# A change to a kernel

A Trainium2 kernel in raw Bass. Each change is traced through the code before it is run; then its result is given, and at the end why.

## The inputs

From the reference program:

~~~python
D_MODEL = 1024
BATCH = 1
SEQ = 512
DEPTH = 2
EPS = 1e-6
N_EVEN = (DEPTH + 1) // 2
N_ODD = DEPTH // 2
A_WIDTH = D_MODEL // 2
A_GROUPS = 8
CONV_A_WIDTH = 31
B_WIDTH = D_MODEL // 2
B_HEADS = 4
B_HEAD_DIM = B_WIDTH // B_HEADS
CHUNK = 128
EVEN_IN = 2 * A_WIDTH + 2 * B_WIDTH
EVEN_MIX = A_WIDTH + B_WIDTH
C_WIDTH = D_MODEL
CONV_C_WIDTH = 3
ODD_IN = 3 * C_WIDTH
PEER_HEADS = 8
N_KEYS = 128
N_EXPERTS = N_KEYS * N_KEYS
D_KEY = 256
D_KEY_HALF = D_KEY // 2
PEER_TOPK = 16
PEER_CHUNK = 128
kernel_name = "hybrid_conv_gmlp_shortconv_peer_adaln"
_drawn_inputs = setup_inputs
def setup_inputs(seed: int = 0) -> dict:
    key = jax.random.key(seed)
    ks = jax.random.split(key, 32)
    f32 = jnp.float32
    nrm = lambda k, shape, s: jax.random.normal(k, shape, f32) * s
    D = D_MODEL
    return {
        "x": nrm(ks[0], (BATCH, SEQ, D), 1.0),
        "c": nrm(ks[1], (BATCH, D), 1.0),
        "mod_w": nrm(ks[2], (DEPTH, D, 6 * D), 0.5 * D ** -0.5),
        "mod_b": nrm(ks[3], (DEPTH, 6 * D), 0.02),
        "norm1_g": 1.0 + nrm(ks[4], (DEPTH, D), 0.02),
        "norm2_g": 1.0 + nrm(ks[5], (DEPTH, D), 0.02),
        "ev_w_in": nrm(ks[6], (N_EVEN, D, EVEN_IN), D ** -0.5),
        "ev_conv_w": nrm(ks[7], (N_EVEN, CONV_A_WIDTH, A_WIDTH), CONV_A_WIDTH ** -0.5),
        "ev_conv_b": nrm(ks[8], (N_EVEN, A_WIDTH), 0.02),
        "ev_cln_g": 1.0 + nrm(ks[9], (N_EVEN, A_WIDTH), 0.02),
        "ev_cln_b": nrm(ks[10], (N_EVEN, A_WIDTH), 0.02),
        "ev_gln_g": 1.0 + nrm(ks[11], (N_EVEN, B_WIDTH), 0.02),
        "ev_gln_b": nrm(ks[12], (N_EVEN, B_WIDTH), 0.02),
        "ev_ws": nrm(ks[13], (N_EVEN, B_HEADS, CHUNK, CHUNK), CHUNK ** -0.5),
        "ev_bs": nrm(ks[14], (N_EVEN, B_HEADS, CHUNK), 0.02),
        "ev_w_out": nrm(ks[15], (N_EVEN, EVEN_MIX, D), EVEN_MIX ** -0.5),
        "od_w_in": nrm(ks[16], (N_ODD, D, ODD_IN), D ** -0.5),
        "od_conv_w": nrm(ks[17], (N_ODD, CONV_C_WIDTH, C_WIDTH), CONV_C_WIDTH ** -0.5),
        "od_w_out": nrm(ks[18], (N_ODD, C_WIDTH, D), C_WIDTH ** -0.5),
        "pk_wq": nrm(ks[19], (DEPTH, D, PEER_HEADS * D_KEY), D ** -0.5),
        "pk_subkeys": nrm(ks[20], (DEPTH, 2, N_KEYS, D_KEY_HALF), D_KEY_HALF ** -0.5),
        "pk_u": nrm(ks[21], (DEPTH, N_EXPERTS, D), D ** -0.5),
        "pk_v": nrm(ks[22], (DEPTH, N_EXPERTS, D), 1.0),
        "final_g": 1.0 + nrm(ks[23], (D,), 0.02),
    }
def setup_inputs(seed=0):
    import zlib
    import numpy as np
    out = dict(_drawn_inputs(seed))
    spreads = {}
    factors = {'ev_cln_g': 3.003,
     'ev_cln_b': 3.17,
     'ev_gln_g': 3.475,
     'ev_gln_b': 3.734,
     'ev_bs': 3.338,
     'final_g': 2.901}
    for name, (base, spread) in spreads.items():
        noise = np.random.default_rng([zlib.crc32(name.encode()), seed]).standard_normal(out[name].shape)
        drawn = base * np.exp(spread * noise) if base else spread * noise
        out[name] = __import__('jax').numpy.asarray(drawn.astype(out[name].dtype))
    for name, factor in factors.items():
        out[name] = (out[name] * factor).astype(out[name].dtype)
    return out
~~~

## The kernel

This version passes the check below. Parts that the changes do not touch are left out, as marked.

~~~python
from contextlib import ExitStack
import numpy as np
import concourse.bass as bass
from concourse import mybir
F32 = mybir.dt.float32
F32R = mybir.dt.float32r
BF16 = mybir.dt.bfloat16
U32 = mybir.dt.uint32
I32 = mybir.dt.int32
ALU = mybir.AluOpType
ACT = mybir.ActivationFunctionType
AX_X = mybir.AxisListType.X
P = 128
D = 1024
KC = D // P
T = 512
EPS = 1e-6
AC = 512 // P
TAPS = 31
HEADS = 8
TOPK = 16
# ... lines 22 to 28 stand in the diff
EVAC = {}
_g = _b = 0
for _name, _n, _banked in [("ev_in", EV_IN, 1), ("ev_out", EV_OUT, 1), ("q0", Q_TILES, 1), ("u0", EXPERT_TILES, 1),
                           ("v0", EXPERT_TILES, 0), ("od_in", OD_IN, 1), ("od_out", OD_OUT, 1), ("q1", Q_TILES, 1),
                           ("u1", EXPERT_TILES, 1), ("v1", EXPERT_TILES, 0)]:
    BASE[_name], EVAC[_name] = _g, _b
    _g += _n
# ... lines 36 to 42 stand in the diff
TAIL_TILES = EXPERT_TILES - TB * TILES_PER_BLOCK - T // GROUP
ROWS = [(a, TOPK // (a + 1)) for a in range(TOPK // 2)]
OFFS = np.cumsum([0] + [n for _, n in ROWS]).tolist()
# ... lines 46 to 58 stand in the diff
        def sem(name):
            return ctx.enter_context(nc.semaphore(name))
        ps = [ctx.enter_context(nc.psum_tensor(f"bank{i}", [P, 512], F32)) for i in range(8)]
        x = sb("x", [P, KC, T])
        h_hi = sb("h_hi", [P, KC, T], F32R)
        h_lo = sb("h_lo", [P, KC, T], F32R)
        w_raw = sb("w_raw", [P, RING, D])
# ... lines 66 to 69 left out
        oh_j = sb("oh_j", [P, 2, GROUP, 3, NK], BF16)
# ... lines 71 to 88 left out
        i_f = sb("i_f", [P, HEADS * TOPK])
        j_f = sb("j_f", [P, HEADS * TOPK])
        gate = sb("gate", [P, HEADS, TOPK])
# ... lines 92 to 98 stand in the diff
        bs = sb("bs", [P, AC, P])
        ones = sb("ones", [P, P])
        ident = sb("ident", [P, P])
# ... lines 102 to 104 left out
        def part(at, *dims):
            n = int(np.prod(dims))
            v = shared[:, at:at + n]
            if len(dims) == 2:
                return v.rearrange("p (a b) -> p a b", a=dims[0])
            if len(dims) == 3:
                return v.rearrange("p (a b c) -> p a b c", a=dims[0], b=dims[1])
            return v
        sq = part(0, KC, T)
        PAD = TAPS - 1
        z = part(0, 4, T)
        a_pad = part(2048, AC, T + PAD + 2)
        conv = part(4224, AC, T)
        v_c = part(6272, AC, T)
        u_c = part(8320, AC, T)
        v_tok = part(10368, AC, T)
        ln_sq = part(12416, AC, T)
# ... lines 122 to 127 stand in the diff
        pick = part(4096, TOPK, NCAND)
        scores = part(8192, TB, 2 * HEADS, NK)
# ... lines 130 to 142 stand in the diff
                 "oh_ready g_mm g_ev p_ready ph_ready pl_ready z_free").split()
        S = {n: sem(n) for n in names}
        def col(name, i):
            return cols[:, COLS[name] + i:COLS[name] + i + 1]
# ... lines 147 to 177 stand in the diff
                    for s in range(RING):
                        load(i, s)
                def load_products(j4, s):
                    sp.dma_start(act_ring[:, s, :], act_dram[j4 * RING + s]).then_inc(act_ld[s], 16)
                    sp.dma_start(g_ring[:, s, :].rearrange("p (b t) -> p b t", t=HALF),
                                 gate_dram[:, :, j4 * RING + s, :].rearrange("b p t -> p b t")
# ... lines 184 to 200 stand in the diff
                sp.dma_start(out[:, k, :], sq[:, k, :]).then_inc(S["stored"], 16)
            sp.wait_ge(S["stored"], 16 * KC)
        @block.gpsimd
        def _(pool):
            nc.gpsimd.memset(ones[:], 1.0)
            nc.gpsimd.iota(iota_i[:], [[1, P]], base=0, channel_multiplier=0)
            nc.gpsimd.memset(ident[:], 0.0).then_inc(S["pool_chain"], 1)
# ... lines 208 to 214 stand in the diff
                for s in range(RING):
                    pool.wait_ge(S["hi_ready"], i * RING + s + 1)
                    nc.gpsimd.tensor_tensor(w_lo[:, s % 2, :], w_raw[:, s, :], w_hi[:, s % 2, :].bitcast(F32),
                                            ALU.subtract).then_inc(S["lo_ready"], 1)
        @block.scalar
        def _(act):
            chain = [0]
            def link(ins):
                chain[0] += 1
                ins.then_inc(S["act_chain"], 1)
# ... lines 225 to 231 stand in the diff
            def evacuate(grp, s, dst, func, bank, **kw):
                act.wait_ge(S["tile_done"], grp * RING + s + 1)
                nc.scalar.activation(dst, ps[bank][:], func, **kw).then_inc(S["evac"], 1)
# ... lines 235 to 244 stand in the diff
                    return
                for k in range(KC):
                    act.wait_ge(S["t_ready"], n * KC + k + 1)
                    nc.scalar.activation(h_hi[:, k, :], sq[:, k, :], ACT.Identity, bias=shift(k)
                                         ).then_inc(S["hh_ready"], 1)
            def ln_act(m, src, finish):
                act.wait_ge(S["ln_t"], 2 * m + 1)
                for c in range(AC):
                    ins = nc.scalar.activation(ln_sq[:, c, :], src[:, c, :], ACT.Square)
                ins.then_inc(S["ln_sqd"], 1)
                act.wait_ge(S["ln_var"], m + 1)
                nc.scalar.activation(stat[:, 1, :], stat[:, 0, :], ACT.Sqrt).then_inc(S["ln_sd"], 1)
# ... lines 257 to 267 stand in the diff
                    step(base + i, q[:, i, :], ACT.Copy)
                for grp in range(TB * 4):
# ... lines 270 to 274 left out
                def expert_step(grp, s):
                    rounds = grp + l * EXPERT_TILES // RING
                    if not (isinstance(grp, int) and grp == 0 and l == 0):
                        act.wait_ge(act_st[s], rounds * 16)
                    evacuate(grp + first, s, act_ring[:, s, :], ACT.Gelu, s % 2)
                    make_hi(grp + first, s + 2)
                    act.wait_ge(S["evac"], EVAC[f"u{l}"] + grp * RING + s + 1)
                    act.dma_start(act_dram[grp * RING + s], act_ring[:, s, :]).then_inc(act_st[s], 16)
# ... lines 283 to 295 left out
                at = TB * per
                with act.Fori(0, TB) as b:
                    for half in range(2):
                        act.wait_ge(g_st[half], b * 16 + (l * TB + 1) * 16)
                        with act.Fori(0, HALF // GROUP // RING) as r:
                            for s in range(RING):
                                expert_step(b * 4 + half * 2 + r + at, s)
                                for w in range(2):
                                    act.wait_ge(S["g_mm"], b * 32 + r * 8 + (l * 2 * T // GROUP + half * 16 + 2 * s + w + 1))
                                    nc.scalar.copy(
                                        gate_st[:, half, :, bass.ds(r * (RING * GROUP) + (s * GROUP + 4 * w), 4)]
                                        .rearrange("p j t -> p t j"),
                                        ps[2 + w][:].rearrange("p (t j) -> p t j", t=4)).then_inc(S["g_ev"], 1)
                        act.wait_ge(S["g_ev"], b * 32 + (l * 2 * T // GROUP + half * 16 + 16 + 2))
                        act.dma_start(gate_dram[b * 2 + half], gate_st[:, half, :, :]).then_inc(g_st[half], 16)
# ... lines 311 to 315 left out
                def prod_hi(grp, s, head=False):
                    grp, s = grp + s // RING, s % RING
                    act.wait_ge(S["p_ready"], grp * RING + (l * EXPERT_TILES + s + 1))
                    if not head:
                        act.wait_ge(S["tile_done"], (grp + first) * RING + s - 1)
                    nc.scalar.activation(h_hi[:, s % 2, :], prod[:, s % 2, :], ACT.Copy).then_inc(S["ph_ready"], 1)
                prod_hi(0, 0, True)
                last = EXPERT_TILES // RING - 1
# ... lines 324 to 327 left out
                for s in range(RING):
                    if s < RING - 1:
# ... lines 330 to 344 stand in the diff
                step(2 * c, z[:, 2 * (c % 2), :], ACT.Copy)
                step(2 * c + 1, z[:, 2 * (c % 2) + 1, :], ACT.Sigmoid)
# ... lines 347 to 350 left out
            def finish_v():
# ... lines 352 to 354 left out
                for c in range(AC):
                    act.wait_ge(S["v_tr"], c + 1)
                    nc.scalar.copy(v_tok[:, c, :], ps[2 + c % 2][:]).then_inc(S["v_tok_ready"], 1)
            def finish_a():
# ... lines 359 to 361 left out
                for c in range(AC):
                    nc.scalar.activation(h_hi[:, c, :], conv[:, c, :], ACT.Copy).then_inc(S["hh_ready"], 1)
                for c in range(AC):
                    act.wait_ge(S["bout"], c + 1)
# ... lines 366 to 371 stand in the diff
            norm_act(2, lambda k: modc(1, 0, k))
            for c in range(KC):
# ... lines 374 to 379 left out
            for c in range(KC):
                act.wait_ge(S["z_free"], c + 1)
                nc.scalar.activation(h_hi[:, c, :], y_c[:, c, :], ACT.Copy).then_inc(S["hh_ready"], 1)
# ... lines 383 to 387 left out
        def _(dve):
            chain = [0]
            def link(ins, plus=0):
                chain[0] += 1
                ins.then_inc(S["dve_chain"], 1)
                dve.wait_ge(S["dve_chain"], plus + chain[0])
# ... lines 394 to 400 left out
            def norm_dve(n, gain_col, shift):
                dve.wait_ge(S["ssum"], n + 1)
# ... lines 403 to 425 stand in the diff
                dve.wait_ge(S["ln_sd"], m + 1)
                inverse_root()
                for c in range(AC):
                    ins = V.scalar_tensor_tensor(out=src[:, c, :], in0=src[:, c, :], scalar=col(gain_name, c),
                                                 in1=stat[:, 2, :], op0=ALU.mult, op1=ALU.mult)
                ins.then_inc(S["ln_t"], 1)
# ... lines 432 to 438 stand in the diff
                with dve.Fori(0, TB) as b:
                    plus = b * LINKS
# ... lines 441 to 508 left out
                    V.tensor_tensor(gate[:], gate[:], gate_z[:].unsqueeze(2).to_broadcast([P, HEADS, TOPK]),
                                    ALU.mult).then_inc(S["tr_read"], 1)
# ... lines 511 to 537 left out
                def gated(grp, s, head=False):
                    grp, s = grp + s // RING, s % RING
                    dve.wait_ge(act_ld[s], grp * 16 + (l * EXPERT_TILES // RING + 1) * 16)
                    dve.wait_ge(g_ld[s], grp * 16 + (l * EXPERT_TILES // RING + 1) * 16)
                    if not head:
                        dve.wait_ge(S["pl_ready"], grp * RING + (l * EXPERT_TILES + s - 1))
                    V.tensor_tensor(prod[:, s % 2, :], act_ring[:, s, :], g_ring[:, s, :], ALU.mult
                                    ).then_inc(S["p_ready"], 1)
                def prod_lo(grp, s):
                    dve.wait_ge(S["ph_ready"], grp * RING + (l * EXPERT_TILES + s + 1))
                    V.tensor_tensor(h_lo[:, s % 2, :], prod[:, s % 2, :], h_hi[:, s % 2, :].bitcast(F32),
                                    ALU.subtract).then_inc(S["pl_ready"], 1)
# ... lines 550 to 605 stand in the diff
                                ps[6 + c % 2][:].rearrange("p (n t) -> p n t", t=P),
                                bs[:, c:c + 1, :].to_broadcast([P, T // P, P]), ALU.add).then_inc(S["mixed_read"], 1)
                dve.wait_ge(S["mixed_read"], c + 1)
                V.tensor_tensor(u_c[:, c, :], u_c[:, c, :], z[:, c % 2, :], ALU.mult).then_inc(S["bout"], 1)
            for c in range(KC):
                dve.wait_ge(S["hh_ready"], KC + c + 1)
                src = conv[:, c, :] if c < AC else u_c[:, c - AC, :]
                V.tensor_tensor(h_lo[:, c, :], src, h_hi[:, c, :].bitcast(F32), ALU.subtract
                                ).then_inc(S["hl_ready"], 1)
# ... lines 615 to 620 stand in the diff
            for c in range(KC):
                m = c % 2
                dve.wait_ge(S["evac"], EVAC["od_in"] + 3 * c + 3)
# ... lines 624 to 629 left out
                V.tensor_tensor(y_c[:, c, :], y_c[:, c, :], zc[:, 2, :], ALU.mult).then_inc(S["z_free"], 1)
            dve.wait_ge(S["z_free"], KC)
            for c in range(KC):
                dve.wait_ge(S["hh_ready"], 3 * KC + KC + c + 1)
                V.tensor_tensor(h_lo[:, c, :], y_c[:, c, :], h_hi[:, c, :].bitcast(F32), ALU.subtract
                                ).then_inc(S["hl_ready"], 1)
# ... lines 636 to 640 left out
        def _(pe):
            MM = nc.tensor.matmul
# ... lines 643 to 649 stand in the diff
                o = ps[s % 2][:]
# ... lines 651 to 687 stand in the diff
                    if grp >= 2:
                        pe.wait_ge(S["sc_ev"], l * TB * 4 + grp - 1)
# ... lines 690 to 694 left out
                first, banked = BASE[f"u{l}"] // RING, EVAC[f"u{l}"]
# ... lines 696 to 705 left out
                at = TB * per
# ... lines 707 to 718 left out
                at += T // GROUP // RING
                with pe.Fori(0, EXPERT_TILES // RING - at) as i:
# ... lines 721 to 728 stand in the diff
                    pe.wait_ge(S["pl_ready"], grp * RING + (l * EXPERT_TILES + s + 1))
# ... lines 730 to 738 stand in the diff
                    accumulate(0, s, s == 0, False)
                with pe.Fori(1, last) as i:
                    for s in range(RING):
# ... lines 742 to 761 stand in the diff
                    pe.wait_ge(S["v_tok_ready"], c - 1)
                for n in range(T // P):
# ... lines 764 to 770 stand in the diff
                    pe.wait_ge(S["mixed_read"], c - 1)
                for n in range(T // P):
# ... lines 773 to 792 stand in the diff
    import concourse.bacc as bacc
    from concourse.bass_utils import run_bass_kernel_spmd
    a = {n: np.asarray(v) for n, v in inputs.items()}
    def tiles(w, order=None):
        t = w.reshape(KC, P, -1, P).transpose(2, 1, 0, 3)
        return t if order is None else t[order]
# ... lines 799 to 810 left out
    stream = np.empty((TILES, P, D), a["x"].dtype)
    at = 0
    for p in parts:
# ... lines 814 to 820 stand in the diff
        columns(a["c"]), columns(a["mod_b"]), columns(a["norm1_g"]), columns(a["norm2_g"]),
        a["ev_conv_w"][0].reshape(TAPS, AC, P).transpose(2, 1, 0).reshape(P, AC * TAPS),
        columns(a["ev_conv_b"]), columns(a["ev_cln_g"]), columns(a["ev_cln_b"]), columns(a["ev_gln_g"]),
        columns(a["ev_gln_b"]), a["od_conv_w"][0].reshape(3, KC, P).transpose(2, 1, 0).reshape(P, 3 * KC),
# ... lines 825 to 831 stand in the diff
        "ws_in": a["ev_ws"][0].transpose(2, 0, 1),
        "bs_in": np.broadcast_to(a["ev_bs"][0][None], (P, AC, P)),
# ... lines 834 to 839 left out
    act_dram = nc.dram_tensor("act_dram", [EXPERT_TILES, P, T], F32).ap()
    gate_dram = nc.dram_tensor("gate_dram", [T // HALF, P, NK, HALF], F32).ap()
    build(nc, out=out, act_dram=act_dram, gate_dram=gate_dram, **args)
# ... lines 843 to 845 left out
~~~

## The check

Each version is built for the chip and then run in the instruction-level simulator with its race detector on. The run must end, and the outputs must be finite and agree with the reference within bounds. A version can fail by a data race, a semaphore race, a deadlock, NaN or inf, wrong values, a read of memory that it has not written, or a refusal by the build. The simulator fills memory that was never written with NaN and refuses most reads of bytes that still belong to an earlier tile.

## Change 1, to the kernel above

~~~diff
--- before.py
+++ after.py
@@ -22,7 +22,12 @@
 NK = 128
 TB = T // P
 LOWEST = -3.0e38
-MOD_TILES = 2 * 6 * KC
+MOD = 2 * 6 * KC
+MOD_A = 2 * KC
+MOD_B = 4 * KC
+MOD_C = 6 * KC
+MOD_B_RING = 3
+MOD_C_ROUNDS = MOD_C // 2
 EV_IN, EV_OUT, OD_IN, OD_OUT = 16, KC, 3 * KC, KC
 Q_TILES, EXPERT_TILES = 2 * HEADS, NK
 BASE = {}
@@ -36,7 +41,7 @@
     _b += _n * _banked
 TILES = _g
 RING = 4
-assert all(b % RING == 0 for b in BASE.values()) and MOD_TILES % RING == 0
+assert all(b % RING == 0 for b in BASE.values()) and MOD_A % RING == 0
 TILES_PER_BLOCK = 12
 GROUP = 8
 HALF = 64
@@ -46,13 +51,13 @@
 NCAND = OFFS[-1] + TOPK // 2
 COLS = {}
 _c = 0
-for _name, _n in [("c", KC), ("mod_b", MOD_TILES), ("norm1_g", 2 * KC), ("norm2_g", 2 * KC), ("conv_w", AC * TAPS),
+for _name, _n in [("c", KC), ("mod_b", MOD), ("norm1_g", 2 * KC), ("norm2_g", 2 * KC), ("conv_w", AC * TAPS),
                   ("conv_b", AC), ("cln_g", AC), ("cln_b", AC), ("gln_g", AC), ("gln_b", AC),
                   ("od_conv_w", 3 * KC), ("final_g", KC)]:
     COLS[_name] = _c
     _c += _n
 NCOLS = _c
-def build(nc, stream, mod_stream, x_in, cols_in, sk_in, ws_in, bs_in, out, act_dram, gate_dram):
+def build(nc, stream, mod_rows, mod_cols, x_in, c_in, cols_in, sk_in, ws_in, bs_in, out, act_dram, gate_dram):
     with ExitStack() as ctx:
         def sb(name, shape, dt=F32):
             return ctx.enter_context(nc.sbuf_tensor(name, shape, dt))
@@ -92,7 +97,8 @@
         gate_z = sb("gate_z", [P, HEADS])
         cols = sb("cols", [P, NCOLS])
         c_act = sb("c_act", [P, KC])
-        mod = sb("mod", [P, MOD_TILES])
+        c_row = sb("c_row", [P, D])
+        mod = sb("mod", [P, MOD])
         gain = sb("gain", [P, 4, KC])
         sk = sb("sk", [P, 2, 2, NK])
         ws = sb("ws", [P, AC, P])
@@ -122,6 +128,7 @@
         zc = part(0, 4, T)
         m_pad = part(2048, 2, T + 4)
         y_c = part(4096, KC, T)
+        y_slot = part(12416, 2, T)
         q = part(0, Q_TILES, T)
         work = part(0, 2 * HEADS, NK)
         work2 = part(2048, 2 * HEADS, NK)
@@ -130,13 +137,17 @@
         gate_st = part(0, 2, NK, HALF)
         g_ring = part(0, RING, T)
         prod = part(2048, 2, T)
+        mod_c_ring = part(4096, 2, D)
+        mod_b_ring = oh_j[:].rearrange("p a b c d -> p (a b c d)").bitcast(F32).rearrange("p (a b) -> p a b", b=D)
         stat = act_ring
         ld = [sem(f"ld{i}") for i in range(RING)]
         act_st = [sem(f"act_st{i}") for i in range(RING)]
         act_ld = [sem(f"act_ld{i}") for i in range(RING)]
         g_ld = [sem(f"g_ld{i}") for i in range(RING)]
+        mod_b_ld = [sem(f"mod_b_ld{i}") for i in range(MOD_B_RING)]
+        mod_c_ld = [sem(f"mod_c_ld{i}") for i in range(2)]
         g_st = [sem(f"g_st{i}") for i in range(2)]
-        names = ("inputs consts mod_done c_ready mod_ready hi_ready lo_ready tile_done evac hh_ready hl_ready "
+        names = ("inputs c_in consts mod_a_done mod_b_done mod_c_done c_ready mod_ready hi_ready lo_ready tile_done evac hh_ready hl_ready "
                  "x_ready sq_ready ssum var_ready sd_ready t_ready glu_done act_chain dve_chain pool_chain "
                  "ln_mm ln_sqd ln_var ln_sd ln_t ln_out v_tr v_tok_ready mixed mixed_read bout "
                  "top_step out_ready stored sc_mm sc_ev topk exp_in exp_out tr_mm tr_read "
@@ -147,31 +158,38 @@
         def modc(l, which, k):
             i = l * 6 * KC + which * KC + k
             return mod[:, i:i + 1]
+        def out_bank(k):
+            return ps[(k + 5) % 8][:]
         block = ctx.enter_context(nc.Block())
         @block.sync
         def _(sp):
-            sp.dma_start(cols[:], cols_in).then_inc(S["inputs"], 16)
-            sp.dma_start(sk[:], sk_in).then_inc(S["inputs"], 16)
-            sp.dma_start(ws[:], ws_in).then_inc(S["inputs"], 16)
-            sp.dma_start(bs[:], bs_in).then_inc(S["inputs"], 16)
-            sp.dma_start(x[:], x_in).then_inc(S["inputs"], 16)
-            def load_mod(grp, s, wait):
+            sp.dma_start(c_row[:], c_in).then_inc(S["c_in"], 16)
+            def load_mod_a(grp, s, wait):
                 if wait:
-                    sp.wait_ge(S["mod_done"], grp * RING + s - RING + 1)
-                sp.dma_start(w_raw[:, s, :], mod_stream[grp * RING + s]).then_inc(ld[s], 16)
+                    sp.wait_ge(S["mod_a_done"], grp * RING + s - RING + 1)
+                sp.dma_start(w_raw[:, s, :], mod_rows[grp * RING + s]).then_inc(ld[s], 16)
             for s in range(RING):
-                load_mod(0, s, False)
-            with sp.Fori(1, MOD_TILES // RING) as i:
-                for s in range(RING):
-                    load_mod(i, s, True)
+                load_mod_a(0, s, False)
+            with sp.Fori(1, MOD_A // RING) as i:
+                for s in range(RING):
+                    load_mod_a(i, s, True)
             def load(grp, s):
                 sp.wait_ge(S["hi_ready"], grp * RING + s - RING + 1)
                 sp.wait_ge(S["lo_ready"], grp * RING + s - RING + 1)
                 sp.dma_start(w_raw[:, s, :], stream[grp * RING + s]).then_inc(ld[s], 16)
             for s in range(RING):
-                sp.wait_ge(S["mod_done"], MOD_TILES - RING + s + 1)
+                sp.wait_ge(S["mod_a_done"], MOD_A - RING + s + 1)
                 sp.dma_start(w_raw[:, s, :], stream[s]).then_inc(ld[s], 16)
-            at = 1
+            at = BASE["ev_out"] // RING + 1
+            with sp.Fori(1, at) as i:
+                for s in range(RING):
+                    load(i, s)
+            for s in range(MOD_B_RING):
+                sp.dma_start(mod_b_ring[:, s, :], mod_cols[s]).then_inc(mod_b_ld[s], 16)
+            for m in range(MOD_B_RING, MOD_B):
+                s = m % MOD_B_RING
+                sp.wait_ge(S["mod_b_done"], m - MOD_B_RING + 1)
+                sp.dma_start(mod_b_ring[:, s, :], mod_cols[m]).then_inc(mod_b_ld[s], 16)
             for l in range(2):
                 first = BASE[f"v{l}"] // RING
                 with sp.Fori(at, first) as i:
@@ -184,17 +202,29 @@
                                  ).then_inc(g_ld[s], 16)
                 for s in range(RING):
                     load(first, s)
-                for r in range(RING):
-                    sp.wait_ge(act_st[r], 16 * (l + 1) * EXPERT_TILES // RING)
                 for r in range(2):
                     sp.wait_ge(g_st[r], 16 * ((l + 1) * T // HALF // 2 + 1))
                 for s in range(RING):
+                    sp.wait_ge(act_st[s], 16 * (l + 1) * EXPERT_TILES // RING)
                     load_products(0, s)
-                with sp.Fori(1, EXPERT_TILES // RING) as i:
+                def expert_loads(i):
                     for s in range(RING):
                         load(i + first, s)
                         sp.wait_ge(S["p_ready"], i * RING + (l * EXPERT_TILES + s - RING + 1))
                         load_products(i, s)
+                rounds = 0
+                if l == 0:
+                    rounds = MOD_C_ROUNDS
+                    for s in range(2):
+                        sp.dma_start(mod_c_ring[:, s, :], mod_rows[MOD_A + s]).then_inc(mod_c_ld[s], 16)
+                    with sp.Fori(1, rounds) as i:
+                        expert_loads(i)
+                        for s in range(2):
+                            sp.wait_ge(S["mod_c_done"], i * 2 + s - 1)
+                            sp.dma_start(mod_c_ring[:, s, :], mod_rows[i * 2 + (MOD_A + s)]
+                                         ).then_inc(mod_c_ld[s], 16)
+                with sp.Fori(max(rounds, 1), EXPERT_TILES // RING) as i:
+                    expert_loads(i)
                 at = first + EXPERT_TILES // RING
             for k in range(KC):
                 sp.wait_ge(S["out_ready"], k + 1)
@@ -208,7 +238,7 @@
             pool.wait_ge(S["pool_chain"], 1)
             nc.gpsimd.affine_select(out=ident[:], in_=ident[:], compare_op=ALU.not_equal, fill=1.0, base=0,
                                     pattern=[[-1, P]], channel_multiplier=1)
-            pool.wait_ge(S["inputs"], 80)
+            pool.wait_ge(S["inputs"], 16 * N_INPUTS)
             nc.gpsimd.affine_select(out=ws[:], in_=ws[:], compare_op=ALU.is_ge, fill=0.0, base=0,
                                     pattern=[[0, AC], [1, P]], channel_multiplier=-1).then_inc(S["consts"], 1)
             with pool.Fori(0, TILES // RING) as i:
@@ -225,7 +255,7 @@
                 act.wait_ge(S["act_chain"], chain[0])
             def make_hi(grp, s, first=False):
                 grp, s = grp + s // RING, s % RING
-                act.wait_ge(ld[s], (grp + MOD_TILES // RING) * 16 + 16)
+                act.wait_ge(ld[s], (grp + MOD_A // RING) * 16 + 16)
                 if not first:
                     act.wait_ge(S["tile_done"], grp * RING + s - 1)
                 nc.scalar.activation(w_hi[:, s % 2, :], w_raw[:, s, :], ACT.Copy).then_inc(S["hi_ready"], 1)
@@ -235,10 +265,14 @@
             def step(g, dst, func, **kw):
                 evacuate(g // RING, g % RING, dst, func, g % 2, **kw)
                 make_hi(g // RING, g % RING + 2)
+            def square(k):
+                nc.scalar.activation(sq[:, k, :], x[:, k, :], ACT.Square).then_inc(S["sq_ready"], 1)
             def norm_act(n, shift):
-                act.wait_ge(S["x_ready"], XR[n])
-                for k in range(KC):
-                    nc.scalar.activation(sq[:, k, :], x[:, k, :], ACT.Square).then_inc(S["sq_ready"], 1)
+                if n not in RESIDUAL:
+                    for k in range(KC):
+                        if n:
+                            act.wait_ge(S["x_ready"], XR[n] - KC + k + 1)
+                        square(k)
                 act.wait_ge(S["var_ready"], n + 1)
                 nc.scalar.activation(stat[:, 1, :], stat[:, 0, :], ACT.Sqrt).then_inc(S["sd_ready"], 1)
                 if shift is None:
@@ -257,11 +291,14 @@
                 act.wait_ge(S["ln_t"], 2 * m + 2)
                 finish()
             def residual_act(name, l):
-                base = BASE[name]
+                base, had = BASE[name], XR[{"ev_out": 0, "od_out": 2}[name]]
                 for k in range(KC):
-                    if k >= 2:
-                        act.wait_ge(S["x_ready"], XR[{"ev_out": 0, "od_out": 2}[name]] + k - 1)
-                    step(base + k, z[:, k % 2, :], ACT.Identity, scale=modc(l, 2, k))
+                    step(base + k, y_slot[:, k % 2, :], ACT.Identity, scale=modc(l, 2, k))
+                    if k:
+                        act.wait_ge(S["x_ready"], had + k)
+                        square(k - 1)
+                act.wait_ge(S["x_ready"], had + KC)
+                square(KC - 1)
             def peer_act(l):
                 base = BASE[f"q{l}"]
                 for i in range(Q_TILES):
@@ -330,15 +367,21 @@
                         prod_hi(last, s + 1)
                     if (last + first) * RING + s + 2 < TILES:
                         make_hi(last + first, s + 2)
+            act.dma_start(cols[:], cols_in).then_inc(S["inputs"], 16)
+            act.dma_start(x[:], x_in).then_inc(S["inputs"], 16)
+            act.dma_start(sk[:], sk_in).then_inc(S["inputs"], 16)
+            act.dma_start(ws[:], ws_in).then_inc(S["inputs"], 16)
+            act.dma_start(bs[:], bs_in).then_inc(S["inputs"], 16)
             for half in range(2):
                 act.sem_inc(g_st[half], 16)
             act.sem_inc(S["g_ev"], 2)
-            act.wait_ge(S["inputs"], 80)
+            act.wait_ge(S["c_in"], 16)
+            nc.scalar.activation(c_row[:], c_row[:], ACT.Silu).then_inc(S["c_ready"], 1)
+            act.wait_ge(S["inputs"], 16 * N_INPUTS)
             nc.scalar.activation(c_act[:], cols[:, COLS["c"]:COLS["c"] + KC], ACT.Silu).then_inc(S["c_ready"], 1)
+            norm_act(0, lambda k: modc(0, 0, k))
             make_hi(0, 0, True)
             make_hi(0, 1, True)
-            act.wait_ge(S["mod_ready"], 1)
-            norm_act(0, lambda k: modc(0, 0, k))
             for c in range(AC):
                 if c >= 2:
                     act.wait_ge(S["glu_done"], c - 1)
@@ -366,6 +409,7 @@
                     nc.scalar.activation(h_hi[:, AC + c, :], u_c[:, c, :], ACT.Copy).then_inc(S["hh_ready"], 1)
             ln_act(0, v_c, finish_v)
             ln_act(1, conv, finish_a)
+            act.wait_ge(S["mod_ready"], 2)
             residual_act("ev_out", 0)
             norm_act(1, lambda k: modc(0, 3, k))
             peer_act(0)
@@ -403,23 +447,25 @@
                 V.tensor_scalar(stat[:, 0, :], ps[5][:], 1.0 / D, EPS, ALU.mult, ALU.add).then_inc(S["var_ready"], 1)
                 dve.wait_ge(S["sd_ready"], n + 1)
                 inverse_root()
-                for k in range(KC):
-                    ins = V.scalar_tensor_tensor(out=sq[:, k, :], in0=x[:, k, :], scalar=gain_col(k),
-                                                 in1=stat[:, 2, :], op0=ALU.mult, op1=ALU.mult)
-                    ins.then_inc(S["t_ready"] if shift else S["out_ready"], 1)
-                if not shift:
-                    return
-                for k in range(KC):
-                    dve.wait_ge(S["hh_ready"], HR[n] + k + 1)
-                    V.scalar_tensor_tensor(out=h_lo[:, k, :], in0=sq[:, k, :], scalar=shift(k),
-                                           in1=h_hi[:, k, :].bitcast(F32), op0=ALU.add, op1=ALU.subtract
-                                           ).then_inc(S["hl_ready"], 1)
-            def ln_dve(m, src, gain_name):
+                for k in range(KC + 2):
+                    if k < KC:
+                        V.scalar_tensor_tensor(out=sq[:, k, :], in0=x[:, k, :], scalar=gain_col(k),
+                                               in1=stat[:, 2, :], op0=ALU.mult, op1=ALU.mult
+                                               ).then_inc(S["t_ready"] if shift else S["out_ready"], 1)
+                    if k >= 2 and shift:
+                        c = k - 2
+                        dve.wait_ge(S["hh_ready"], HR[n] + c + 1)
+                        V.scalar_tensor_tensor(out=h_lo[:, c, :], in0=sq[:, c, :], scalar=shift(c),
+                                               in1=h_hi[:, c, :].bitcast(F32), op0=ALU.add, op1=ALU.subtract
+                                               ).then_inc(S["hl_ready"], 1)
+            def ln_centre(m, src):
                 dve.wait_ge(S["ln_mm"], 2 * m + 1)
                 link(V.tensor_scalar(stat[:, 0, :], ps[4][:], 1.0 / (AC * P), None, ALU.mult))
                 for c in range(AC):
                     ins = V.tensor_tensor(src[:, c, :], src[:, c, :], stat[:, 0, :], ALU.subtract)
                 ins.then_inc(S["ln_t"], 1)
+            def ln_scale(m, src, gain_name):
+                dve.wait_ge(S["ln_t"], 2 * m + 1)
                 dve.wait_ge(S["ln_mm"], 2 * m + 2)
                 V.tensor_scalar(stat[:, 0, :], ps[4][:], 1.0 / (AC * P), EPS, ALU.mult, ALU.add
                                 ).then_inc(S["ln_var"], 1)
@@ -432,7 +478,7 @@
             def residual_dve(name):
                 for k in range(KC):
                     dve.wait_ge(S["evac"], EVAC[name] + k + 1)
-                    V.tensor_tensor(x[:, k, :], x[:, k, :], z[:, k % 2, :], ALU.add).then_inc(S["x_ready"], 1)
+                    V.tensor_tensor(x[:, k, :], x[:, k, :], y_slot[:, k % 2, :], ALU.add).then_inc(S["x_ready"], 1)
             def peer_dve(l):
                 LINKS = 20
                 base = chain[0]
@@ -550,56 +596,82 @@
                 gated(0, 0, True)
                 gated(0, 1, True)
                 last = EXPERT_TILES // RING - 1
-                with dve.Fori(0, last) as i:
+                def products(i):
                     for s in range(RING):
                         prod_lo(i, s)
                         gated(i, s + 2)
+                rounds = 0
+                if l == 0:
+                    rounds = MOD_C_ROUNDS
+                    with dve.Fori(0, rounds) as i:
+                        products(i)
+                        for s in range(2):
+                            dve.wait_ge(mod_c_ld[s], i * 16 + 16)
+                            mod_row_sum(mod_c_ring[:, s, :], mod[:, bass.ds(i * 2 + (MOD - MOD_C + s), 1)]
+                                        ).then_inc(S["mod_c_done"], 1)
+                with dve.Fori(rounds, last) as i:
+                    products(i)
                 for s in range(RING):
                     prod_lo(last, s)
                     if s < 2:
                         gated(last, s + 2)
                 dve.wait_ge(S["tile_done"], first + EXPERT_TILES)
                 for k in range(KC):
-                    ins = V.scalar_tensor_tensor(out=x[:, k, :], in0=ps[k][:], scalar=modc(l, 5, k), in1=x[:, k, :],
+                    ins = V.scalar_tensor_tensor(out=x[:, k, :], in0=out_bank(k), scalar=modc(l, 5, k), in1=x[:, k, :],
                                                  op0=ALU.mult, op1=ALU.add)
                     ins.then_inc(S["x_ready"], 1)
+            def mod_row_sum(w, dst):
+                return V.scalar_tensor_tensor(out=w, in0=w, scalar=1.0, in1=c_row[:], op0=ALU.mult, op1=ALU.mult,
+                                              accum_out=dst)
+            def add_bias(at, n, src):
+                link(V.tensor_tensor(mod[:, at:at + n], src, cols[:, COLS["mod_b"] + at:COLS["mod_b"] + at + n],
+                                     ALU.add))
+            def norm_gain(n):
+                l, which = n // 2, n % 2
+                at = l * 6 * KC + (1 + 3 * which) * KC
+                name = COLS[("norm1_g", "norm2_g")[which]] + l * KC
+                return V.scalar_tensor_tensor(out=gain[:, n, :], in0=mod[:, at:at + KC], scalar=1.0,
+                                              in1=cols[:, name:name + KC], op0=ALU.add, op1=ALU.mult)
+            dve.wait_ge(S["c_ready"], 1)
+            with dve.Fori(0, MOD_A // RING) as i:
+                for s in range(RING):
+                    dve.wait_ge(ld[s], i * 16 + 16)
+                    mod_row_sum(w_raw[:, s, :], mod[:, bass.ds(i * RING + s, 1)]).then_inc(S["mod_a_done"], 1)
+            dve.wait_ge(S["mod_a_done"], MOD_A)
             dve.wait_ge(S["consts"], 1)
             V.tensor_copy(iota_bf[:], iota_i[:])
             V.tensor_copy(iota_f[:], iota_i[:])
-            dve.wait_ge(S["mod_done"], MOD_TILES)
-            link(V.tensor_tensor(mod[:], ps[4][:, 0:MOD_TILES],
-                                 cols[:, COLS["mod_b"]:COLS["mod_b"] + MOD_TILES], ALU.add))
-            for n in range(4):
-                l, which = n // 2, n % 2
-                at = l * 6 * KC + (1 + 3 * which) * KC
-                name = COLS[("norm1_g", "norm2_g")[which]] + l * KC
-                ins = V.scalar_tensor_tensor(out=gain[:, n, :], in0=mod[:, at:at + KC], scalar=1.0,
-                                             in1=cols[:, name:name + KC], op0=ALU.add, op1=ALU.mult)
-            ins.then_inc(S["mod_ready"], 1)
+            add_bias(0, MOD_A, mod[:, 0:MOD_A])
+            norm_gain(0).then_inc(S["mod_ready"], 1)
             dve.wait_ge(S["mod_ready"], 1)
             norm_dve(0, lambda k: gain[:, 0, k:k + 1], lambda k: modc(0, 0, k))
             dve.wait_ge(S["hl_ready"], KC)
-            V.memset(a_pad[:, :, 0:PAD], 0.0)
-            for c in range(AC):
+            link(V.memset(a_pad[:, :, 0:PAD], 0.0))
+            def convolve(c):
                 dve.wait_ge(S["evac"], 2 * c + 2)
                 V.tensor_tensor(a_pad[:, c, PAD:PAD + T], z[:, 2 * (c % 2), :], z[:, 2 * (c % 2) + 1, :], ALU.mult
                                 ).then_inc(S["glu_done"], 1)
-            dve.wait_ge(S["glu_done"], AC)
-            for c in range(AC):
-                ins = V.tensor_scalar(conv[:, c, :], a_pad[:, c, 0:T], col("conv_w", c * TAPS), col("conv_b", c),
-                                      ALU.mult, ALU.add)
-            link(ins)
-            before = chain[0]
-            with dve.Fori(1, TAPS) as tap:
-                for c in range(AC):
-                    ins = V.scalar_tensor_tensor(out=conv[:, c, :], in0=a_pad[:, c, bass.ds(tap, T)],
-                                                 scalar=cols[:, bass.ds(tap + (COLS["conv_w"] + c * TAPS), 1)],
-                                                 in1=conv[:, c, :], op0=ALU.mult, op1=ALU.add)
-                ins.then_inc(S["dve_chain"], 1)
-                dve.wait_ge(S["dve_chain"], tap + before)
-            chain[0] = before + TAPS - 1
-            ln_dve(0, v_c, "gln_g")
-            ln_dve(1, conv, "cln_g")
+                dve.wait_ge(S["glu_done"], c + 1)
+                link(V.tensor_scalar(conv[:, c, :], a_pad[:, c, 0:T], col("conv_w", c * TAPS), col("conv_b", c),
+                                     ALU.mult, ALU.add))
+                before = chain[0]
+                with dve.Fori(1, TAPS) as tap:
+                    V.scalar_tensor_tensor(out=conv[:, c, :], in0=a_pad[:, c, bass.ds(tap, T)],
+                                           scalar=cols[:, bass.ds(tap + (COLS["conv_w"] + c * TAPS), 1)],
+                                           in1=conv[:, c, :], op0=ALU.mult, op1=ALU.add
+                                           ).then_inc(S["dve_chain"], 1)
+                    dve.wait_ge(S["dve_chain"], tap + before)
+                chain[0] = before + TAPS - 1
+            for c in range(AC - 1):
+                convolve(c)
+            ln_centre(0, v_c)
+            convolve(AC - 1)
+            ln_scale(0, v_c, "gln_g")
+            ln_centre(1, conv)
+            dve.wait_ge(S["mod_b_done"], MOD_B)
+            add_bias(MOD_A, MOD_B, ps[5][:, 0:MOD_B])
+            norm_gain(1).then_inc(S["mod_ready"], 1)
+            ln_scale(1, conv, "cln_g")
             for c in range(AC):
                 dve.wait_ge(S["mixed"], c + 1)
                 V.tensor_tensor(z[:, c % 2, :].rearrange("p (n t) -> p n t", t=P),
@@ -615,6 +687,11 @@
             residual_dve("ev_out")
             norm_dve(1, lambda k: gain[:, 1, k:k + 1], lambda k: modc(0, 3, k))
             peer_dve(0)
+            dve.wait_ge(S["mod_c_done"], MOD_C)
+            add_bias(MOD_A + MOD_B, MOD_C, mod[:, MOD_A + MOD_B:MOD])
+            norm_gain(2)
+            norm_gain(3).then_inc(S["mod_ready"], 1)
+            dve.wait_ge(S["mod_ready"], 3)
             norm_dve(2, lambda k: gain[:, 2, k:k + 1], lambda k: modc(1, 0, k))
             dve.wait_ge(S["hl_ready"], HR[2] + KC)
             link(V.memset(m_pad[:, :, 0:2], 0.0))
@@ -643,7 +720,7 @@
             def operands_ready(grp, s):
                 pe.wait_ge(S["hi_ready"], grp * RING + s + 1)
                 pe.wait_ge(S["lo_ready"], grp * RING + s + 1)
-            def project(grp, s, banked):
+            def project(grp, s, banked, operand=None):
                 operands_ready(grp, s)
                 if banked is not None:
                     pe.wait_ge(S["evac"], banked - 1)
@@ -651,37 +728,42 @@
                 for k in range(KC):
                     hi = w_hi[:, s % 2, k * P:(k + 1) * P]
                     lo = w_lo[:, s % 2, k * P:(k + 1) * P]
+                    if operand is not None:
+                        pe.wait_ge(S["hh_ready"], operand * KC + k + 1)
                     MM(o, hi, h_hi[:, k, :], start=(k == 0), stop=False)
-                    MM(o, hi, h_lo[:, k, :], start=False, stop=False)
-                    ins = MM(o, lo, h_hi[:, k, :], start=False, stop=(k == KC - 1))
+                    MM(o, lo, h_hi[:, k, :], start=False, stop=False)
+                    if operand is not None:
+                        pe.wait_ge(S["hl_ready"], operand * KC + k + 1)
+                    ins = MM(o, hi, h_lo[:, k, :], start=False, stop=(k == KC - 1))
                 ins.then_inc(S["tile_done"], 1)
-            def projections(name, n):
+            def projections(name, n, operand):
                 g, b = BASE[name] // RING, EVAC[name]
-                if b == 0:
-                    for s in range(RING):
-                        project(g, s, None if s < 2 else s)
-                    g, b, n = g + 1, b + RING, n - RING
-                with pe.Fori(0, n // RING) as i:
+                for s in range(RING):
+                    project(g, s, None if b + s < 2 else b + s, operand if s == 0 else None)
+                with pe.Fori(1, n // RING) as i:
                     for s in range(RING):
                         project(i + g, s, i * RING + (b + s))
-            def operand_built(r):
-                pe.wait_ge(S["hh_ready"], (r + 1) * KC)
-                pe.wait_ge(S["hl_ready"], (r + 1) * KC)
+            def projections_and_squares(name, operand, n):
+                g, b = BASE[name] // RING, EVAC[name]
+                for k in range(KC + 2):
+                    if k < KC:
+                        project(g + k // RING, k % RING, b + k, operand if k == 0 else None)
+                    if k >= 2:
+                        square_sum(n, k - 2)
+            def square_sum(n, k):
+                pe.wait_ge(S["sq_ready"], n * KC + k + 1)
+                ins = MM(ps[5][:], ones[:], sq[:, k, :], start=(k == 0), stop=(k == KC - 1))
+                if k == KC - 1:
+                    ins.then_inc(S["ssum"], 1)
             def sum_squares(n):
                 for k in range(KC):
-                    pe.wait_ge(S["sq_ready"], n * KC + k + 1)
-                    ins = MM(ps[5][:], ones[:], sq[:, k, :], start=(k == 0), stop=(k == KC - 1))
-                ins.then_inc(S["ssum"], 1)
-            def ln_sums(m, src):
+                    square_sum(n, k)
+            def ln_sum(src):
                 for c in range(AC):
                     ins = MM(ps[4][:], ones[:], src[:, c, :], start=(c == 0), stop=(c == AC - 1))
                 ins.then_inc(S["ln_mm"], 1)
-                pe.wait_ge(S["ln_sqd"], m + 1)
-                for c in range(AC):
-                    ins = MM(ps[4][:], ones[:], ln_sq[:, c, :], start=(c == 0), stop=(c == AC - 1))
-                ins.then_inc(S["ln_mm"], 1)
             def peer_pe(l):
-                projections(f"q{l}", Q_TILES)
+                projections(f"q{l}", Q_TILES, 2 + 3 * l)
                 pe.wait_ge(S["evac"], EVAC[f"u{l}"])
                 for grp in range(TB * 4):
                     b = grp // 4
@@ -721,8 +803,8 @@
                     for s in range(RING):
                         project(i + (at + first), s, i * RING + (banked + at * RING + s))
                 first = BASE[f"v{l}"] // RING
-                pe.wait_ge(S["evac"], banked + EXPERT_TILES)
                 pe.wait_ge(S["g_ev"], (l + 1) * 2 * T // GROUP + 2)
+                pe.wait_ge(S["evac"], banked + EXPERT_TILES - 1)
                 def accumulate(grp, s, start, stop):
                     operands_ready(grp + first, s)
                     pe.wait_ge(S["ph_ready"], grp * RING + (l * EXPERT_TILES + s + 1))
@@ -730,9 +812,11 @@
                     for k in range(KC):
                         hi = w_hi[:, s % 2, k * P:(k + 1) * P]
                         lo = w_lo[:, s % 2, k * P:(k + 1) * P]
-                        MM(ps[k][:], hi, h_hi[:, s % 2, :], start=start, stop=False)
-                        MM(ps[k][:], hi, h_lo[:, s % 2, :], start=False, stop=False)
-                        ins = MM(ps[k][:], lo, h_hi[:, s % 2, :], start=False, stop=stop)
+                        if start and k == 4:
+                            pe.wait_ge(S["evac"], banked + EXPERT_TILES)
+                        MM(out_bank(k), hi, h_hi[:, s % 2, :], start=start, stop=False)
+                        MM(out_bank(k), hi, h_lo[:, s % 2, :], start=False, stop=False)
+                        ins = MM(out_bank(k), lo, h_hi[:, s % 2, :], start=False, stop=stop)
                     ins.then_inc(S["tile_done"], 1)
                 last = EXPERT_TILES // RING - 1
                 for s in range(RING):
@@ -742,20 +826,22 @@
                         accumulate(i, s, False, False)
                 for s in range(RING):
                     accumulate(last, s, False, s == RING - 1)
-            pe.wait_ge(S["c_ready"], 1)
-            with pe.Fori(0, MOD_TILES // RING) as i:
-                for s in range(RING):
-                    pe.wait_ge(ld[s], i * 16 + 16)
-                    for k in range(KC):
-                        ins = MM(ps[4][:, bass.ds(i * RING + s, 1)], w_raw[:, s, k * P:(k + 1) * P],
-                                 c_act[:, k:k + 1], start=(k == 0), stop=(k == KC - 1))
-                    ins.then_inc(S["mod_done"], 1)
+            pe.wait_ge(S["inputs"], 16 * N_INPUTS)
             pe.wait_ge(S["consts"], 1)
             sum_squares(0)
-            operand_built(0)
-            projections("ev_in", EV_IN)
+            projections("ev_in", EV_IN, 0)
             pe.wait_ge(S["evac"], EV_IN)
-            ln_sums(0, v_c)
+            ln_sum(v_c)
+            pe.wait_ge(S["ln_sqd"], 1)
+            ln_sum(ln_sq)
+            pe.wait_ge(S["c_ready"], 2)
+            for m in range(MOD_B):
+                s = m % MOD_B_RING
+                pe.wait_ge(mod_b_ld[s], 16 * (m // MOD_B_RING + 1))
+                for k in range(KC):
+                    ins = MM(ps[5][:, m:m + 1], mod_b_ring[:, s, k * P:(k + 1) * P], c_act[:, k:k + 1],
+                             start=(k == 0), stop=(k == KC - 1))
+                ins.then_inc(S["mod_b_done"], 1)
             for c in range(AC):
                 pe.wait_ge(S["ln_out"], c + 1)
                 if c >= 2:
@@ -764,7 +850,7 @@
                     ins = nc.tensor.transpose(ps[2 + c % 2][:, n * P:(n + 1) * P], v_c[:, c, n * P:(n + 1) * P],
                                               ident[:])
                 ins.then_inc(S["v_tr"], 1)
-            ln_sums(1, conv)
+            ln_sum(conv)
             for c in range(AC):
                 pe.wait_ge(S["v_tok_ready"], c + 1)
                 if c >= 2:
@@ -773,20 +859,18 @@
                     ins = MM(ps[6 + c % 2][:, n * P:(n + 1) * P], v_tok[:, c, n * P:(n + 1) * P], ws[:, c, :],
                              start=True, stop=True)
                 ins.then_inc(S["mixed"], 1)
-            operand_built(1)
-            projections("ev_out", EV_OUT)
-            sum_squares(1)
-            operand_built(2)
+                if c == 1:
+                    pe.wait_ge(S["ln_sqd"], 2)
+                    ln_sum(ln_sq)
+            projections_and_squares("ev_out", 1, 1)
             peer_pe(0)
             sum_squares(2)
-            operand_built(3)
-            projections("od_in", OD_IN)
-            operand_built(4)
-            projections("od_out", OD_OUT)
-            sum_squares(3)
-            operand_built(5)
+            projections("od_in", OD_IN, 3)
+            projections_and_squares("od_out", 4, 3)
             peer_pe(1)
             sum_squares(4)
+N_INPUTS = 5
+RESIDUAL = (1, 3)
 XR = [0, KC, 2 * KC, 3 * KC, 4 * KC]
 HR = [0, 2 * KC, 3 * KC, 5 * KC, 6 * KC]
 def kernel(**inputs):
@@ -814,7 +898,9 @@
         stream[at:at + len(p)].reshape(len(p), P, KC, P)[:] = p
         at += len(p)
     assert at == TILES
-    mod_stream = np.concatenate([tiles(a["mod_w"][l]) for l in range(2)]).reshape(MOD_TILES, P, D)
+    rows = a["mod_w"].transpose(0, 2, 1).reshape(MOD, P, D)
+    mod_rows = np.concatenate([rows[:MOD_A], rows[MOD - MOD_C:]])
+    mod_cols = tiles(a["mod_w"][0])[MOD_A:MOD_A + MOD_B].reshape(MOD_B, P, D)
     def columns(v):
         return v.reshape(-1, P).T
     cols = np.concatenate([
@@ -825,7 +911,9 @@
         columns(a["final_g"])], axis=1)
     arrays = {
         "stream": stream,
-        "mod_stream": mod_stream,
+        "mod_rows": mod_rows,
+        "mod_cols": mod_cols,
+        "c_in": np.broadcast_to(a["c"], (P, D)),
         "x_in": a["x"][0].T.reshape(KC, P, T).transpose(1, 0, 2),
         "cols_in": cols,
         "sk_in": a["pk_subkeys"].transpose(3, 0, 1, 2),
~~~

### Trace

1. Hunks in order.
 - Constants: MOD=96, MOD_A=16, MOD_B=32, MOD_C=48, 24 C rounds; `mod_stream` becomes `mod_rows`/`mod_cols`.
 - `c_row` (4 KiB per partition). `y_slot` at shared 12416..13440, `mod_c_ring` at 4096..6144, `mod_b_ring` over `oh_j`. New semaphores and `out_bank`.
 - SP: three modulation streams, per-slot `act_st` waits, C loads inside the expert loop.
 - ACT: input DMAs, moved squares, residual through `y_slot`, `norm_act(0)` before `make_hi`.
 - DVE: row sums, interleaved norm, per-channel convolution, split layer norm, gains in three parts.
 - PE: per-chunk operand waits, squares among projections, mod B on bank 5, rotated output banks.
 - Host: row and column layouts.

2. Layout. Row tile m has `w[d, m*128+p]` with d along the free axis, and `c_row` holds c on every partition, so the sum of products is the modulation column. `tiles(...)[m]` is [p, k, q], and mod B contracts p of chunk k with `c_act[:, k]`. Ranges 0..15, 16..47, 48..95 tile the 96 columns; `mod_rows` index `MOD_A + 2i + s` meets destination `MOD - MOD_C + 2i + s` = 48+2i+s. `oh_j` has 2*8*3*128 = 6144 bf16 = 3072 fp32 = three rows of 1024.

3. Mod A. Can a load overwrite a row being summed? Group 1, slot 0 waits `mod_a_done` 1, and group 3, slot 3 waits 12. The first stream load waits 13+s. `ld[s]` ends mod A at 64, and `make_hi(0,0)` asks (0+4)*16+16 = 80. The in-place `out=w` is finished by the same increment. DVE needs only `c_ready` 1, given after the Silu of `c_row`. `add_bias` reads `cols` after `consts`, which the pool raises after `inputs` 80.

4. Removed `mod_ready` wait on ACT before `norm_act(0)`. The bias `modc(0,0,k)` is read after `t_ready`, and DVE raises that after `link` and `wait_ge(S["mod_ready"], 1)`; ordered. Gate and shift columns for the rest of layer 0 follow `mod_ready` 2 on ACT. On DVE, gain 1 is read after `evac` values that ACT gave past that wait. Layer 1 follows `mod_ready` 3.

5. Does SP stall weights for mod B? It first loads groups 1..4; `load(4,3)` needs `hi_ready` 16, which step 13 of ev_in gives. Tiles 16..19 are then in the ring. PE reaches mod B after `ln_sqd` 1, which needs DVE's convolutions 0..2 and `ln_centre(0)`; none needs tile 20. Load m=3 waits `mod_b_done` 1, m=31 waits 29; PE waits 16*(m//3+1). Nothing circular.

6. Bank 5. Square sums of norm 0 are read before `hl_ready`, which PE awaits in the first project. Mod B columns then use it one complete group at a time: each start clears bits over the bank, not data, as the Trainium skill's PSUM page says, and no earlier column accumulates again. DVE reads after `mod_b_done` 32; the next square sum needs `sq_ready` 9, behind `x_ready`, behind that DVE read. One PSUM operand in `add_bias`: legal. `oh_j` is next written in `peer_dve`, later on DVE than `mod_b_done`.

7. Convolution. `glu_done` c-1 lets ACT reuse z: for c=3 it needs 2, given as convolve(1) begins. `ln_centre(0)` needs all 16 evacuations, which do not need `glu_done` 4, so placing it before convolve(3) is safe. z slots 2,3 stay unwritten until convolve(3) has read them. Tap waits run before+1..before+30 and `chain[0]` follows.

8. Layer norm counts. `ln_mm`: v_c 1, its squares 2, conv 3, its squares 4, matching waits 1,2,3,4. `ln_sum(conv)` follows `ln_out`, which follows `ln_t` 2, after convolve(3)'s last wait. The fourth sum sits after mixing c=1 and waits `ln_sqd` 2, which needs `ln_centre(1)` only; DVE reads `mixed` after `ln_scale(1)`, and PE waits `mixed_read` only from c=2. No cycle.

9. Residual. Slot reuse: step 2 overwrites slot 0 after the wait `had+1`; step 7 after `had+6`, when chunk 5 has been added. ev_out starts at 0, od_out at 16. `square(k-1)` follows `x_ready` had+k. PE's `square_sum(k-2)` needs ACT step k-1, whose tile is already issued. sq overlies z, a_pad, zc and m_pad, whose DVE uses precede `x_ready`. `y_slot` overlies `ln_sq`, last read by PE before any ev_out tile. Banks in project: evac b+s-1 covers tile b+s-2; od_out squares use bank 5 against 0 and 1.

10. Norm interleave. DVE issues t 0, 1, 2 before waiting hh of chunk 0; ACT needs only `t_ready` 1. The last two trips only finish chunks 6 and 7. PE's first project waits hh and hl chunk by chunk and later tiles inherit that. With `shift` None, only `out_ready` is raised.

11. Per-slot `act_st`. Could product work overwrite h_hi under the last u projection? `load_products(0,0)` may start with tile 127 unfinished, but `prod_hi(0,0,True)` is after ACT's evacuation of tile 127, which waited its `tile_done`; h_lo follows `ph_ready`. `act_ring[s]` is loaded after its final store, and g_ring after both `g_st` waits.

12. Output banks 5,6,7,0,1,2,3,4. Before k=0 the wait is 127 evacuations, covering bank 0 (tile 126); bank 1 comes at k=4, behind `evac` 128. Banks 2 and 3 follow `g_ev`. At the end DVE reads bank 5 first, so `square_sum(2,0)` after `x_ready` 9 writes bank 5 while DVE is on others. Later projections into 0 and 1 need the whole norm.

13. Mod C. Region 4096..6144 lies outside g_ring and prod, and gate stores were awaited. SP trip 1 issues group 1 loads, then waits `mod_c_done` 1; DVE's products(0) needs `gated(1,0)` and `gated(1,1)`, already issued. Trip 23 waits 45 and 46; DVE sums 24*2 = 48 rows, with `mod_c_ld` 16i+16. DVE continues 24..30 plus the tail, SP 24..31. Closed by `wait_ge(S["mod_c_done"], MOD_C)`.

14. Space: 4 KiB is added; several allocations are left out, so the total cannot be formed. The accumulator's reduction under `accum_out` on `scalar_tensor_tensor` is taken as a sum; the Trainium skill does not say how that builder call chooses it.

15. No fault was found. The riskiest access is the first output accumulation over banks that ACT has just evacuated, closed by the `ph_ready` wait before k=0 and again by `pe.wait_ge(S["evac"], banked + EXPERT_TILES)` at k=4. The remaining doubts are `accum_out` and SBUF space. The forecast is a pass.

Verdict before the run: it passes the check (chance of passing: 82 in 100).

### Result

The version passed the check.

## Why change 1 passed

A near version failed with a data race:

~~~text
PsumBankConflict: PSUM bank conflict (core 0): PE WRITE(bank5) and the earlier DVE READ(bank5) both use PSUM bank 5, partitions 0-31, and nothing orders them: the earlier instruction is DVE instruction #3329 and engine PE is only synchronized with DVE instructions through #3324.
[cut]
~~~

From that version to this one:

~~~diff
--- before.py
+++ after.py
@@ -159,4 +159,6 @@
             i = l * 6 * KC + which * KC + k
             return mod[:, i:i + 1]
+        def out_bank(k):
+            return ps[(k + 5) % 8][:]
         block = ctx.enter_context(nc.Block())
         @block.sync
@@ -616,5 +618,5 @@
                 dve.wait_ge(S["tile_done"], first + EXPERT_TILES)
                 for k in range(KC):
-                    ins = V.scalar_tensor_tensor(out=x[:, k, :], in0=ps[k][:], scalar=modc(l, 5, k), in1=x[:, k, :],
+                    ins = V.scalar_tensor_tensor(out=x[:, k, :], in0=out_bank(k), scalar=modc(l, 5, k), in1=x[:, k, :],
                                                  op0=ALU.mult, op1=ALU.add)
                     ins.then_inc(S["x_ready"], 1)
@@ -802,6 +804,6 @@
                         project(i + (at + first), s, i * RING + (banked + at * RING + s))
                 first = BASE[f"v{l}"] // RING
-                pe.wait_ge(S["evac"], banked + EXPERT_TILES)
                 pe.wait_ge(S["g_ev"], (l + 1) * 2 * T // GROUP + 2)
+                pe.wait_ge(S["evac"], banked + EXPERT_TILES - 1)
                 def accumulate(grp, s, start, stop):
                     operands_ready(grp + first, s)
@@ -811,7 +813,9 @@
                         hi = w_hi[:, s % 2, k * P:(k + 1) * P]
                         lo = w_lo[:, s % 2, k * P:(k + 1) * P]
-                        MM(ps[k][:], hi, h_hi[:, s % 2, :], start=start, stop=False)
-                        MM(ps[k][:], hi, h_lo[:, s % 2, :], start=False, stop=False)
-                        ins = MM(ps[k][:], lo, h_hi[:, s % 2, :], start=False, stop=stop)
+                        if start and k == 4:
+                            pe.wait_ge(S["evac"], banked + EXPERT_TILES)
+                        MM(out_bank(k), hi, h_hi[:, s % 2, :], start=start, stop=False)
+                        MM(out_bank(k), hi, h_lo[:, s % 2, :], start=False, stop=False)
+                        ins = MM(out_bank(k), lo, h_hi[:, s % 2, :], start=False, stop=stop)
                     ins.then_inc(S["tile_done"], 1)
                 last = EXPERT_TILES // RING - 1
~~~

The easy place to break is the hand-over of bank 5 after the experts. `square_sum(2, 0)` writes `ps[5]` once `sq_ready` reaches 17. ACT gives that after `act.wait_ge(S["x_ready"], XR[n] - KC + k + 1)`, which is 9 for n=2, k=0. So PE is ordered only behind the first of DVE's eight reads of the output banks.

`return ps[(k + 5) % 8][:]` makes that first read bank 5. The other seven reads touch banks 6, 7, 0, 1, 2, 3 and 4, so the single covered read is the one that matters. The same count at n=4 is 25, again the first read.

The near version read `in0=ps[k][:]`, so bank 5 came sixth and would have needed `x_ready` 14. Its message fits: PE WRITE(bank5) against DVE READ(bank5), with DVE instruction #3329 against synchronization through #3324, five instructions apart, as k=5 is from k=0. Which layer it was is not named; likely the first.

The rule that decides is the message's: two engines on one bank, with nothing ordering them. The PSUM page gives the same hazard for one bank and quadrant. At the start, banks 0 and 1 are met at k=3 and k=4, and the wait under `if start and k == 4:` asks for the last evacuation, which the `ph_ready` wait before k=0 already covers.

On a chip. No chip run of this version is shown, and a pass in the simulator leaves that open.

The trace in hindsight. The forecast was right. Step 12 decided it: "DVE reads bank 5 first, so `square_sum(2,0)` after `x_ready` 9". Step 15 named the start of the accumulation as riskiest; the near run shows the end.

Step 8 is false in "needs `ln_centre(1)` only": ACT runs `ln_act(0, v_c, finish_v)` first, so `ln_sqd` 2 also needs `finish_v` and its `v_tr` 4. PE's transposes precede it, so no cycle follows.

Step 12 is false in "need the whole norm": the first matmul into bank 0 waits `operand * KC + k + 1`, 25, the first `h_hi` chunk. The norm's statistics still put it after all eight reads.

Step 14 guessed at `accum_out` and left space open; the pass settles both for build and simulator.

To carry over. When a consumer's wait is loosened from a whole group of reads to its first increment, check that the PSUM bank the consumer overwrites is the one read by that first instruction.
